# A change to a kernel

A Trainium2 kernel in raw Bass for eight cores. Each change is traced through the code before it is run; then its result is given, and at the end why.

## The inputs

From the reference program:

~~~python
D_MODEL = 1024
BATCH = 8
SEQ = 2048
DEPTH = 1
CHUNK = 64
MEM_LEN = 256
Q_BLOCK = 128
EPS = 1e-6
RET_HEADS = 4
RET_DK = D_MODEL // RET_HEADS
RET_DV = 2 * RET_DK
RET_THETA_BASE = 10000.0
DIFF_HEADS = 8
DIFF_DK = D_MODEL // (2 * DIFF_HEADS)
DIFF_DV = 2 * DIFF_DK
ROPE_THETA = 500000.0
ROT_DIM = DIFF_DK // 4
LAMBDA_INIT_SCALE = 0.1
MEM_HEADS = 4
MEM_DH = D_MODEL // MEM_HEADS
D_FF = 2816
N_BRANCHES = 3
RET_QK_W = RET_HEADS * RET_DK
RET_V_W = RET_HEADS * RET_DV
DIFF_QK_W = DIFF_HEADS * 2 * DIFF_DK
DIFF_V_W = DIFF_HEADS * DIFF_DV
MEM_Q_W = MEM_HEADS * MEM_DH
GATE_W = N_BRANCHES * D_MODEL
IN_SPLITS = (RET_QK_W, RET_QK_W, RET_V_W, RET_V_W, DIFF_QK_W, DIFF_QK_W, DIFF_V_W, MEM_Q_W, GATE_W)
D_IN = int(sum(IN_SPLITS))
IN_OFFSETS = tuple(int(o) for o in np.cumsum(IN_SPLITS)[:-1])
def setup_inputs(seed: int = 0) -> dict:
    key = jax.random.key(seed)
    ks = jax.random.split(key, 32)
    f32 = jnp.float32
    L = DEPTH
    def w(k, shape, fan_in):
        return jax.random.normal(k, shape, f32) * (fan_in ** -0.5)
    def gain(k, shape):
        return 1.0 + 0.05 * jax.random.normal(k, shape, f32)
    offset = jax.random.randint(ks[2], (BATCH, 1), 0, 64) * CHUNK
    positions = (offset + jnp.arange(SEQ)[None, :]).astype(jnp.int32)
    return {
        "x": jax.random.normal(ks[0], (BATCH, SEQ, D_MODEL), f32),
        "mem": jax.random.normal(ks[1], (BATCH, MEM_LEN, D_MODEL), f32),
        "positions": positions,
        "ffn1_norm": gain(ks[3], (L, D_MODEL)),
        "ffn1_w_gate": w(ks[4], (L, D_MODEL, D_FF), D_MODEL),
        "ffn1_w_up": w(ks[5], (L, D_MODEL, D_FF), D_MODEL),
        "ffn1_w_down": w(ks[6], (L, D_FF, D_MODEL), D_FF),
        "mix_norm": gain(ks[7], (L, D_MODEL)),
        "w_in": w(ks[8], (L, D_MODEL, D_IN), D_MODEL),
        "b_gate": 0.01 * jax.random.normal(ks[9], (L, GATE_W), f32),
        "ret_w_o": w(ks[10], (L, RET_V_W, D_MODEL), RET_V_W),
        "diff_q_norm": gain(ks[11], (L, DIFF_DK)),
        "diff_k_norm": gain(ks[12], (L, DIFF_DK)),
        "diff_lambda_q1": LAMBDA_INIT_SCALE * jax.random.normal(ks[13], (L, DIFF_DK), f32),
        "diff_lambda_k1": LAMBDA_INIT_SCALE * jax.random.normal(ks[14], (L, DIFF_DK), f32),
        "diff_lambda_q2": LAMBDA_INIT_SCALE * jax.random.normal(ks[15], (L, DIFF_DK), f32),
        "diff_lambda_k2": LAMBDA_INIT_SCALE * jax.random.normal(ks[16], (L, DIFF_DK), f32),
        "diff_subln": gain(ks[17], (L, DIFF_DV)),
        "diff_w_o": w(ks[18], (L, DIFF_V_W, D_MODEL), DIFF_V_W),
        "mem_norm": gain(ks[19], (L, D_MODEL)),
        "mem_w_kv": w(ks[20], (L, D_MODEL, 2 * MEM_Q_W), D_MODEL),
        "mem_q_norm": gain(ks[21], (L, MEM_DH)),
        "mem_k_norm": gain(ks[22], (L, MEM_DH)),
        "mem_w_o": w(ks[23], (L, MEM_Q_W, D_MODEL), MEM_Q_W),
        "w_out": w(ks[24], (L, D_MODEL, D_MODEL), D_MODEL),
        "ffn2_norm": gain(ks[25], (L, D_MODEL)),
        "ffn2_w_gate": w(ks[26], (L, D_MODEL, D_FF), D_MODEL),
        "ffn2_w_up": w(ks[27], (L, D_MODEL, D_FF), D_MODEL),
        "ffn2_w_down": w(ks[28], (L, D_FF, D_MODEL), D_FF),
        "final_norm": gain(ks[29], (L, D_MODEL)),
    }
~~~

## The kernel

This version passes the check below. Parts that the changes do not touch are left out, as marked.

~~~python
import math
import numpy as np
from contextlib import ExitStack
import concourse.bass as bass
import concourse.mybir as mybir
from concourse.bass_utils import run_bass_kernel_spmd
F32 = mybir.dt.float32
BF16 = mybir.dt.bfloat16
I32 = mybir.dt.int32
AF = mybir.ActivationFunctionType
ALU = mybir.AluOpType
AX = mybir.AxisListType
S = 2048
D = 1024
NT = 16
NB = 4
NG = 11
EPS = 1e-6
SLOT = 4096
TWO_PI = 2.0 * math.pi
RET_H = 4
FCH = (4, 4, 4, 4, 4, 2)
OFF_RQ, OFF_RK, OFF_RV, OFF_RG = 0, 1024, 2048, 4096
OFF_DQ, OFF_DK, OFF_DV, OFF_MQ, OFF_GATE = 6144, 7168, 8192, 9216, 10240
COL_FFN1, COL_MIX, COL_FFN2, COL_MEMN, COL_BG, COL_SUBLN = 0, 8, 16, 24, 32, 56
# ... lines 26 to 28 left out
def _kmaj(m):
    k, n = m.shape
    return np.ascontiguousarray(m.reshape(k // 128, 128, n).transpose(1, 0, 2))
def _cols(v):
    return np.ascontiguousarray(v.reshape(-1, 128).T)
def _prep_weights(inp):
    out = {}
    for tag in ("ffn1", "ffn2"):
# ... lines 37 to 49 left out
        gu = np.empty((128, 2, 8, 256), np.float32)
# ... lines 51 to 81 left out
    out["mem_q"] = mq.reshape(2, 128, 4096)
    mkv = inp["mem_w_kv"][0]
    kv = np.empty((4, 128, 8, 512), np.float32)
    for g in range(4):
# ... lines 86 to 105 stand in the diff
        _cols(inp["diff_subln"][0]),
    ]
    out["cols"] = np.ascontiguousarray(np.concatenate(cols, axis=1))
# ... lines 109 to 116 left out
def _prep_consts():
# ... lines 118 to 122 left out
    cc = np.empty((128, 3 * RET_H), np.float64)
    for h, g in enumerate(gam):
        lg = math.log(g)
        ci = i[None, :]
        ei = i[:, None]
# ... lines 128 to 134 stand in the diff
    ret_inv = (1.0 / (np.float32(10000.0) ** np.linspace(0.0, 1.0, 128, dtype=np.float32))).astype(np.float32)
    rope_inv = (1.0 / (np.float32(500000.0) ** (np.arange(0, 16, 2, dtype=np.float32) / np.float32(16)))).astype(np.float32)
    c["ret_inv"] = ret_inv.reshape(128, 1)
    c["rope_inv"] = np.ascontiguousarray(np.broadcast_to(rope_inv[None, :], (128, 8))).astype(np.float32)
# ... lines 139 to 142 left out
class Tick:
    def __init__(self, sem):
        self.sem = sem
        self.n = 0
    def on(self, ins):
# ... lines 148 to 154 stand in the diff
def sem_at(K, slot_count):
    slot, count = slot_count
    return K.s_w[slot], 16 * count
# ... lines 158 to 160 left out
def norm_act(act, K, m):
    for t in range(NT):
        if m == 0:
            act.wait_ge(K.s_x[t // 4], 16)
# ... lines 165 to 167 left out
    act.wait_ge(K.n_ms, m + 1)
    act.activation(K.rs16[:], K.rs16[:], AF.Sqrt).then_inc(K.n_sq, 1)
    act.wait_ge(K.n_rs, m + 1)
    for t in range(NT):
        if t >= 2:
            act.wait_ge(K.n_tr, 16 * m + t - 1)
        act.activation(K.xn[t % 2], K.X[:, t, :], AF.Copy, scale=K.rs16[:, t:t + 1]).then_inc(K.n_xn, 1)
# ... lines 175 to 199 left out
def ffn_views(K, f, g):
# ... lines 201 to 204 left out
    else:
        gu = K.fslots[K.wplan[("f", f, g, "g")][0]][:, 0:4096].rearrange("p (a k c) -> p a k c", a=2, k=8)
# ... lines 207 to 209 left out
def ffn_pe(pe, K, f):
    cnt, oc = 88 * f, 192 * f
    for g in range(6):
# ... lines 213 to 215 left out
        for tb in range(NB):
            tbs = slice(tb * 512, (tb + 1) * 512)
# ... lines 218 to 235 left out
            for t4 in range(4):
                t = tb * 4 + t4
                for nh in range(2):
# ... lines 239 to 243 left out
                    ins.then_inc(K.f_dn, 1)
                    oc += 1
def ffn_act(act, K, f):
    for cnt in range(88 * f, 88 * (f + 1)):
        act.wait_ge(K.f_gate, cnt + 1)
        if cnt >= 2:
            act.wait_ge(K.f_mul, cnt - 1)
        act.activation(K.SG[cnt % 2], K.ps[cnt % 2], AF.Silu).then_inc(K.f_silu, 1)
def ffn_dve(dve, K, f):
    cnt, oc = 88 * f, 192 * f
    for g in range(6):
        for tb in range(NB):
            for c in range(FCH[g]):
                dve.wait_ge(K.f_silu, cnt + 1)
                dve.wait_ge(K.f_up, cnt + 1)
                dve.tensor_tensor(K.AT[g % 2][:, c, tb * 512:(tb + 1) * 512], K.SG[cnt % 2], K.ps[2 + cnt % 2],
                                  ALU.mult).then_inc(K.f_mul, 1)
                cnt += 1
            for t4 in range(4):
                t = tb * 4 + t4
                for nh in range(2):
                    xs = K.X[:, t, nh * 512:(nh + 1) * 512]
                    dve.wait_ge(K.f_dn, oc + 1)
# ... lines 267 to 365 stand in the diff
    c2 = TWO_PI - c1
    lim = math.pi - 1e-6
    rs = K.rs
    rs.on(dve.tensor_scalar(t1, src, inv, shift * inv + 0.5, ALU.mult, ALU.add))
# ... lines 370 to 395 left out
    sp.dma_start(out=K.r_ang.bitcast(I32), in_=K.dr["pos_rep"]).then_inc(K.s_c4, 16)
# ... lines 397 to 413 left out
def ret_pe(pe, K, h):
    qkey, vkey, gkey = K.wplan[("r", h, "qk")], K.wplan[("r", h, "v")], K.wplan[("r", h, "g")]
    wqk = K.slots[qkey[0]][:, :].rearrange("p (k j c) -> p k j c", k=8, j=4)
    wv = K.slots[vkey[0]][:, :].rearrange("p (k n) -> p k n", k=8)
    wg = K.slots[gkey[0]][:, :].rearrange("p (k n) -> p k n", k=8)
    ps, psb = K.ps, K.psb
# ... lines 420 to 426 left out
    for tb in range(NB):
        hb = 4 * h + tb
        tbs = slice(tb * 512, (tb + 1) * 512)
# ... lines 430 to 439 left out
        for ci in range(4):
# ... lines 441 to 451 left out
        for ci in range(4):
# ... lines 453 to 463 left out
        for ci in range(4):
# ... lines 465 to 472 left out
        for ci in range(4):
            n = tb * 4 + ci
            G = 16 * h + n
# ... lines 476 to 504 left out
def ret_act(act, K, h):
# ... lines 506 to 511 left out
    for tb in range(NB):
        hb = 4 * h + tb
        for ci in range(4):
            act.wait_ge(K.r_v, 4 * hb + ci + 1)
            act.activation(K.VTOK[:, ci, :], K.ps[2 if ci % 2 == 0 else 6], AF.Copy).then_inc(K.r_vc, 1)
        for ci in range(4):
            act.wait_ge(K.r_g, 4 * hb + ci + 1)
            if ci == 0 and hb > 0:
                act.wait_ge(K.r_rob, 4 * hb)
            act.activation(K.SGt[:, ci, :], K.ps[3 if ci % 2 == 0 else 6], AF.Silu).then_inc(K.r_sg, 1)
        for ci in range(4):
            n = tb * 4 + ci
            G = 16 * h + n
            if n < 15:
                for c in range(2):
                    act.wait_ge(K.r_sf, 2 * (15 * h + n) + c + 1)
                    if c == 0:
                        act.wait_ge(K.r_o, G + 1)
                    act.activation(K.Sbf[:, c, :], K.Sf[:, c, :], AF.Copy).then_inc(K.r_sbf, 1)
            act.wait_ge(K.r_o, G + 1)
            if ci == 0:
                act.wait_ge(K.r_rope, 12 * (hb + 1))
# ... lines 534 to 542 stand in the diff
def ret_dve(dve, K, h):
    ps = K.ps
    g128 = float(K.gamma128[h])
    rp = K.rope_n
    for tb in range(NB):
        hb = 4 * h + tb
        tbs = slice(tb * 512, (tb + 1) * 512)
        C, Sn = K.TABC[:, tbs], K.TABS[:, tbs]
        T1, T2 = K.rT1, ps[7]
        if h == 0 and tb == 0:
            dve.wait_ge(K.s_c6, 16)
            dve.wait_ge(K.s_c7, 16)
        if hb > 0:
            dve.wait_ge(K.r_bt, 16 * h + max(4 * tb - 1, 0))
            dve.wait_ge(K.r_sq.sem, 16 * h + 4 * tb)
        for (b0, dst, scale) in ((0, K.QT, 1.0), (4, K.KT, 1.0 / 16.0)):
            pe_, po_ = ps[b0], ps[b0 + 1]
            dve.wait_ge(K.r_qk, 4 * hb + (2 if b0 == 0 else 4))
# ... lines 561 to 571 left out
        for ci in range(4):
            dve.wait_ge(K.r_ktr, 4 * hb + ci + 1)
            dve.tensor_scalar(K.KTOK[:, ci, :], K.psb[4][:, 0:256], K.rdec[:, 8 + h:9 + h], None,
                              ALU.mult).then_inc(K.r_ktok, 1)
        for ci in range(4):
            n = tb * 4 + ci
            G = 16 * h + n
            dve.wait_ge(K.r_sc, G + 1)
            dve.tensor_tensor(K.SCT, ps[5][:, 0:128], K.dmask[:, h, :], ALU.mult).then_inc(K.r_sct, 1)
            if n < 15:
                for c in range(2):
                    q = 2 * (15 * h + n) + c
                    dve.wait_ge(K.r_st, q + 1)
                    if n == 0:
                        if h > 0:
                            dve.wait_ge(K.r_sbf, 30 * h)
                        dve.tensor_copy(K.Sf[:, c, :], ps[c]).then_inc(K.r_sf, 1)
                    else:
# ... lines 590 to 616 stand in the diff
    rs = K.rs
    dve.wait_ge(K.s_c2, 16)
    dve.memset(K.VTd[:, :, :, 128:130], 1.0)
    dve.memset(K.neghalf, -0.5)
    pr = K.small[:, 64:128]
    for i, (a_, b_) in enumerate(((0, 64), (128, 192))):
        rs.on(dve.tensor_tensor(pr, K.rep[:, REP_LAM + a_:REP_LAM + a_ + 64], K.rep[:, REP_LAM + b_:REP_LAM + b_ + 64], ALU.mult))
        dve.wait_ge(rs.sem, rs.n)
        rs.on(dve.reduce_sum(K.small[:, 1 + i:2 + i], pr, AX.X))
        dve.wait_ge(rs.sem, rs.n)
# ... lines 627 to 655 left out
DSTEPS = [(hh, qb, kt) for hh in range(2) for qb in range(NB) for kt in range(4 * (qb + 1))]
# ... lines 657 to 660 left out
    return sum(1 for (hh, qb, kt) in DSTEPS[:i] if kt >= 4 * qb)
# ... lines 662 to 665 left out
def diff_pe(pe, K, gi):
    ps, psb = K.ps, K.psb
    qkey, vkey = K.wplan[("d", gi, "qk")], K.wplan[("d", gi, "v")]
    wqk = K.slots[qkey[0]][:, :].rearrange("p (k n) -> p k n", k=8)
    wv = K.slots[vkey[0]][:, 0:2048].rearrange("p (k n) -> p k n", k=8)
# ... lines 671 to 704 left out
    def scores(i):
        hh, qb, kt = DSTEPS[i]
# ... lines 707 to 729 left out
    for i, (hh, qb, kt) in enumerate(DSTEPS):
# ... lines 731 to 754 left out
    ps, psb = K.ps, K.psb
# ... lines 756 to 776 left out
    for i, (hh, qb, kt) in enumerate(DSTEPS):
# ... lines 778 to 785 left out
def diff_dve(dve, K, gi):
    ps = K.ps
# ... lines 788 to 796 left out
    def stats(t):
        u = 16 * gi + t
        ss = K.small[:, 8 + 8 * (t % 2):16 + 8 * (t % 2)]
# ... lines 800 to 806 left out
    for t in range(NT):
        u = 16 * gi + t
        ss = K.small[:, 8 + 8 * (t % 2):16 + 8 * (t % 2)]
# ... lines 810 to 837 left out
    def finish_first(b):
        fin = 8 * gi + b
        hh, qb = divmod(b, 4)
# ... lines 841 to 868 left out
        dve.scalar_tensor_tensor(MS, MS, 1.0 / 128.0, EL, ALU.mult, ALU.add).then_inc(K.d_fms, 1)
# ... lines 870 to 876 left out
    def finish_third(b):
        fin = 8 * gi + b
        hh, qb = divmod(b, 4)
        dve.wait_ge(K.d_otr, fin + 1)
        dve.tensor_scalar(K.BT[:, 2 * gi + hh, qb * 512:(qb + 1) * 512], K.psb[7][:, 0:512],
                          K.cols[:, COL_SUBLN:COL_SUBLN + 1], 0.8, ALU.mult, ALU.mult).then_inc(K.d_out, 1)
    for b in range(8):
        finish_first(b)
# ... lines 885 to 898 stand in the diff
        if t > 0:
            pool.wait_ge(K.d_pow, 16 * gi + t)
# ... lines 901 to 909 stand in the diff
        if c0 >= 0:
            pool.wait_ge(K.d_exp, NSTEP * gi + i + 1)
            if i == 0:
                pool.wait_ge(K.d_pow, 16 * (gi + 1))
# ... lines 914 to 937 left out
        sp.dma_start(out=K.mWK, in_=K.dr["mem"][mt * 128:(mt + 1) * 128, :]).then_inc(K.s_mem, 16)
def mem_pe(pe, K):
    ps, psb = K.ps, K.psb
# ... lines 941 to 947 left out
    for g in range(4):
        key = K.wplan[("m", "kv", g)]
        wv = K.slots[key[0]][:, :].rearrange("p (k n) -> p k n", k=8)
# ... lines 951 to 969 left out
    for half in range(2):
        key = K.wplan[("m", "q", half)]
        wv = K.slots[key[0]][:, :].rearrange("p (k n) -> p k n", k=8)
# ... lines 973 to 1001 left out
        for hh in range(2):
# ... lines 1003 to 1025 left out
def mem_act(act, K):
    ps, psb = K.ps, K.psb
    sm = K.small[:, 24:25]
    for mt in range(2):
        act.wait_ge(K.s_mem, 16 * (mt + 1))
        act.activation(K.mSQ, K.mWK, AF.Square, accum_out=sm).then_inc(K.m_ss, 1)
# ... lines 1032 to 1036 left out
        act.activation(K.mQB, K.mWK, AF.Copy, scale=sm).then_inc(K.m_xn, 1)
# ... lines 1038 to 1052 left out
    for half in range(2):
# ... lines 1054 to 1087 left out
def mem_dve(dve, K):
    ps, psb = K.ps, K.psb
    sm = K.small[:, 24:25]
# ... lines 1091 to 1122 left out
    for half in range(2):
# ... lines 1124 to 1132 left out
        for b in range(8):
            a = half * 8 + b
            hh, qb = divmod(b, 4)
            h = half * 2 + hh
            dve.wait_ge(K.m_rcp, a + 1)
            for c in range(2):
# ... lines 1139 to 1150 stand in the diff
        sp.wait_ge(K.o_y, t + 1)
        sp.dma_start(out=K.y_d[t * 128:(t + 1) * 128, :], in_=K.OB[t % 2]).then_inc(K.s_y[t % 2], 16)
    sp.wait_ge(K.s_y[0], 16 * 8)
    sp.wait_ge(K.s_y[1], 16 * 8)
def final_act(act, K):
# ... lines 1156 to 1158 left out
    act.wait_ge(K.n_ms, 4)
    act.activation(K.rs16[:], K.rs16[:], AF.Sqrt).then_inc(K.n_sq, 1)
def final_dve(dve, K):
    dve.wait_ge(K.n_ss.sem, 64)
    dve.tensor_scalar(K.rs16[:], K.ss16[:], 1.0 / D, EPS, ALU.mult, ALU.add).then_inc(K.n_ms, 1)
    dve.wait_ge(K.n_sq, 4)
    dve.reciprocal(K.rs16[:], K.rs16[:]).then_inc(K.n_rs, 1)
    dve.wait_ge(K.n_rs, 4)
# ... lines 1167 to 1172 left out
def init_sp(sp, K):
    sp.dma_start(out=K.cols[:], in_=K.dr["cols"]).then_inc(K.s_c1, 16)
    sp.dma_start(out=K.rep[:], in_=K.dr["rep"]).then_inc(K.s_c2, 16)
    for q in range(4):
        sp.dma_start(out=K.X[:, q * 4:(q + 1) * 4, :],
                     in_=K.x_d[q * 512:(q + 1) * 512, :].rearrange("(t p) d -> p t d", p=128)).then_inc(K.s_x[q], 16)
    sp.dma_start(out=K.retinv[:], in_=K.dr["ret_inv"]).then_inc(K.s_c5, 16)
    sp.dma_start(out=K.rdec[:], in_=K.dr["rdec"]).then_inc(K.s_c6, 16)
# ... lines 1181 to 1224 stand in the diff
    K.dr = {}
    def din(name, shape, dt=F32):
        K.dr[name] = nc.dram_tensor(name, list(shape), dt, kind="ExternalInput").ap()
        return K.dr[name]
    K.x_d = din("x", [S, D])
    din("mem", [256, D])
    din("pos_rep", [128, S], I32)
# ... lines 1232 to 1240 stand in the diff
            return es.enter_context(nc.sbuf_tensor("sb_" + name, list(shape), dt))
        K.X = sb("X", [128, NT, D])
        K.HT = sb("HT", [128, 8, S], BF16)
        slot_t = [sb(f"slot{i}", [128, SLOT], BF16) for i in range(4)]
        K.ident = sb("ident", [128, 128], BF16)
        K.ones = sb("ones", [128, 128], BF16)
        K.cols = sb("cols", [128, NCOLS])
        K.rep = sb("rep", [128, NREP])
        K.ss16 = sb("ss16", [128, NT])
        K.rs16 = sb("rs16", [128, NT])
        arena = sb("arena", [128, (72 * 1024 + 512) // 4])
        K.small = sb("small", [128, 136])
        K.rdec = sb("rdec", [128, 12])
        K.retinv = sb("retinv", [128, 1])
        K.ropeinv = sb("ropeinv", [128, 8])
        K.dmask = sb("dmask", [128, RET_H, 128])
        psum = es.enter_context(nc.psum_tensor("ps", [128, 8, 512], F32))
        psum_b = psum.bitcast(BF16)
        K.ps = [psum[:, i, :] for i in range(8)]
        K.ps2 = [psum[:, 2 * i:2 * i + 2, :] for i in range(2)]
        K.psb = [psum_b[:, i, :] for i in range(8)]
# ... lines 1262 to 1266 left out
        def cf(off, shape):
            n = int(np.prod(shape[1:]))
            return shaped(arena[:, off // 4:off // 4 + n], shape)
        def cb(off, shape):
            n = int(np.prod(shape[1:]))
            return shaped(arena_b[:, off // 2:off // 2 + n], shape)
        K.slots = [s[:, :] for s in slot_t]
        K.junk = cb(0, [128, 1024])
        K.xn = [cb(2048, [128, 1024]), cb(4096, [128, 1024])]
        K.AT = [cb(8192 + i * 16384, [128, 4, S]) for i in range(2)]
        K.SG = [cf(40960 + i * 2048, [128, 512]) for i in range(2)]
        K.fslots = K.slots + [cb(45056 + i * 8192, [128, SLOT]) for i in range(3)]
        K.OB = [cf(4096 + i * 4096, [128, 1024]) for i in range(2)]
# ... lines 1280 to 1286 stand in the diff
        K.r_t1 = cf(r0 + 16384, [128, S])
        K.r_t2 = cf(r0 + 24576, [128, S])
        K.r_ang = cf(r0 + 32768, [128, S])
        K.QT = cb(r0 + 16384, [128, 2, 512])
        K.KT = cb(r0 + 18432, [128, 2, 512])
        K.KTOK = cb(r0 + 20480, [128, 4, 256])
        K.VTOK = cb(r0 + 22528, [128, 4, 512])
        K.SGt = cb(r0 + 26624, [128, 4, 512])
        K.Sf = cf(r0 + 30720, [128, 2, 512])
        K.Sbf = cb(r0 + 34816, [128, 2, 512])
        K.SCT = cb(r0 + 36864, [128, 128])
        K.RO = [cb(r0 + 37120, [128, 512]), cb(r0 + 38144, [128, 512])]
        K.rT1 = cf(r0 + 39168, [128, 512])
        K.QKT = cb(r0, [128, 4, S])
        K.VTd = cb(r0 + 16384, [128, 4160]).rearrange("p (t h d) -> p t h d", t=16, h=2)
        K.PT = [cb(r0 + 24704 + i * 2048, [128, 2, 512]) for i in range(3)]
        K.RA = cf(r0 + 24704, [128, 128])
        K.RB = cf(r0 + 24704 + 512, [128, 128])
        K.SQ = [cf(r0 + 30848 + i * 2048, [128, 512]) for i in range(2)]
        K.QKf = cf(r0 + 34944, [128, 512])
        K.QKb = [cb(r0 + 36992 + i * 1024, [128, 512]) for i in range(2)]
        K.AB = K.QKb[0]
        K.CG = cf(r0 + 39040, [128, 16, 32])
        K.neghalf = cf(r0 + 41088, [128, 8])
        K.SG2 = K.dmask[:].rearrange("p h c -> p (h c)").rearrange("p (t c) -> p t c", t=16)
        K.DS8 = cf(r0 + 30848, [128, 16, 8])
        K.DC8 = cf(r0 + 30848 + 512, [128, 16, 8])
        K.d_a = cf(r0 + 32896, [128, 16, 8])
        K.d_t1 = cf(r0 + 32896 + 512, [128, 16, 8])
        K.d_t2 = cf(r0 + 32896 + 1024, [128, 16, 8])
        K.d_pi = cf(r0 + 32896 + 1536, [128, 16]).bitcast(I32)
        K.d_pf = cf(r0 + 32896 + 1600, [128, 16])
        K.MQT = cb(r0, [128, 4, S])
        K.MKT = cb(r0 + 16384, [128, 8, 256])
        K.MV = cb(r0 + 20480, [128, 2, 1024])
        K.MNT = cb(r0 + 24576, [128, 8, 256])
        K.PTm = [cb(r0 + 28672 + m * 1024, [128, 512]) for m in range(2)]
        K.mWK = cf(r0 + 30720, [128, 1024])
        K.mSQ = cf(r0 + 34816, [128, 1024])
        K.mQB = cb(r0 + 38912, [128, 1024])
        def sem(name):
            return es.enter_context(nc.semaphore(name))
# ... lines 1329 to 1338 stand in the diff
             "d_lexp d_sin d_qk d_v d_vc d_sqr d_red d_ms d_pow d_nrm d_rope d_tr d_tc d_sc d_exp d_msk d_pv "
             "d_sub d_fms d_fpow d_ab d_otr d_out").split())
        (K.m_xn, K.m_tr, K.m_mnt, K.m_kv, K.m_nrm, K.m_mv, K.m_gn, K.m_kc, K.m_ktr, K.m_q, K.m_qc, K.m_qtr, K.m_exp,
         K.m_sc, K.m_pv, K.m_out, K.m_ss, K.m_ms, K.m_sq, K.m_rs, K.m_sqr, K.m_red, K.m_var, K.m_rec, K.m_sqt, K.m_ln,
         K.m_rcp) = (sems[x] for x in (
             "m_xn m_tr m_mnt m_kv m_nrm m_mv m_gn m_kc m_ktr m_q m_qc m_qtr m_exp m_sc m_pv m_out m_ss m_ms m_sq "
             "m_rs m_sqr m_red m_var m_rec m_sqt m_ln m_rcp").split())
        (K.s_c0, K.s_c1, K.s_c2, K.s_c3, K.s_c4, K.s_c5, K.s_c6, K.s_c7, K.s_c8, K.s_c9) = (sems[f"s_c{i}"] for i in range(10))
        K.s_mem, K.o_y, K.s_bar = sems["s_mem"], sems["o_y"], sems["s_bar"]
        K.s_x = [sem(f"s_x{q}") for q in range(4)]
        K.s_w = [sem(f"s_w{i}") for i in range(7)]
        K.s_y = [sem(f"s_y{i}") for i in range(2)]
        K.n_ss = Tick(sem("n_ss"))
        K.r_sq = Tick(sem("r_sq"))
        K.rope_n = Tick(sem("r_rope"))
        K.r_rope = K.rope_n.sem
        K.rs = Tick(sem("rs_step"))
        K.dd = Tick(sem("d_step"))
        K.rs_marks = (14, 27, 31, 46, 59)
        block = es.enter_context(nc.Block())
        @block.tensor
        def _(pe):
# ... lines 1361 to 1367 left out
            for pair in range(2):
                ret_pe(pe, K, 2 * pair)
                ret_pe(pe, K, 2 * pair + 1)
                barrier(pe, K, 5 + 2 * pair)
                apply_pe(pe, K, pair)
                barrier(pe, K, 6 + 2 * pair)
# ... lines 1374 to 1376 left out
            barrier(pe, K, 10)
            apply_pe(pe, K, 2)
            barrier(pe, K, 11)
# ... lines 1380 to 1385 stand in the diff
            ffn_pe(pe, K, 1)
            barrier(pe, K, 15)
        @block.scalar
        def _(act):
# ... lines 1390 to 1397 left out
            for pair in range(2):
                ret_act(act, K, 2 * pair)
                ret_act(act, K, 2 * pair + 1)
                barrier(act, K, 5 + 2 * pair)
                apply_act(act, K, pair)
                barrier(act, K, 6 + 2 * pair)
# ... lines 1404 to 1416 left out
            ffn_act(act, K, 1)
            barrier(act, K, 15)
            final_act(act, K)
        @block.vector
        def _(dve):
            dve.memset(K.ones[:], 1.0)
            norm_dve(dve, K, 0)
            barrier(dve, K, 1)
            ffn_dve(dve, K, 0)
            barrier(dve, K, 2)
            norm_dve(dve, K, 1)
            barrier(dve, K, 3)
            rtab_dve(dve, K)
            barrier(dve, K, 4)
            for pair in range(2):
                ret_dve(dve, K, 2 * pair)
                ret_dve(dve, K, 2 * pair + 1)
                barrier(dve, K, 5 + 2 * pair)
                apply_dve(dve, K, pair)
                barrier(dve, K, 6 + 2 * pair)
# ... lines 1437 to 1440 left out
            barrier(dve, K, 10)
            apply_dve(dve, K, 2)
            barrier(dve, K, 11)
# ... lines 1444 to 1449 stand in the diff
            ffn_dve(dve, K, 1)
            barrier(dve, K, 15)
            final_dve(dve, K)
# ... lines 1453 to 1487 stand in the diff
            dtab_sp(sp, K)
# ... lines 1489 to 1495 stand in the diff
_CACHE = {}
def kernel(**inputs):
    inp = {k: np.asarray(v) for k, v in inputs.items()}
# ... lines 1499 to 1522 left out
    return out.astype(np.float32, copy=False)
~~~

## The check

Each version is built for the chip and then run in the instruction-level simulator with its race detector on. The run must end, and the outputs must be finite and agree with the reference within bounds. A version can fail by a data race, a semaphore race, a deadlock, NaN or inf, wrong values, a read of memory that it has not written, or a refusal by the build. The simulator fills memory that was never written with NaN and refuses most reads of bytes that still belong to an earlier tile.

## Change 1, to the kernel above

~~~diff
--- before.py
+++ after.py
@@ -86,20 +86,22 @@
         kv[g] = _kmaj(mkv[:, g * 512:(g + 1) * 512])
     out["mem_kv"] = kv.reshape(4, 128, 4096)
     wo_list = [inp["ret_w_o"][0][0:1024], inp["ret_w_o"][0][1024:2048], inp["diff_w_o"][0], inp["mem_w_o"][0]]
-    gidx = [0, 0, 1, 2]
-    ap_w = np.empty((4, 8, 128, 2, 8, 128), np.float32)
-    for a in range(4):
+    ap0 = np.empty((4, 128, 2, 8, 128), np.float32)
+    for dc in range(8):
+        ap0[dc // 2, :, dc % 2] = _kmaj(wo_list[0][:, dc * 128:(dc + 1) * 128])
+    out["app_r0"] = ap0.reshape(4, 128, 2048)
+    ap_w = np.empty((3, 8, 128, 2, 8, 128), np.float32)
+    for a in range(3):
         for dc in range(8):
-            ap_w[a, dc, :, 0] = _kmaj(wo_list[a][:, dc * 128:(dc + 1) * 128])
-            gc = OFF_GATE + gidx[a] * 1024 + dc * 128
+            ap_w[a, dc, :, 0] = _kmaj(wo_list[a + 1][:, dc * 128:(dc + 1) * 128])
+            gc = OFF_GATE + a * 1024 + dc * 128
             ap_w[a, dc, :, 1] = _kmaj(w_in[:, gc: gc + 128])
-    out["app_w"] = ap_w.reshape(4, 8, 128, 2048)
+    out["app_w"] = ap_w.reshape(3, 8, 128, 2048)
     wout = inp["w_out"][0]
-    wo2 = np.empty((2, 2, 128, 4, 512), np.float32)
-    for half in range(2):
-        for nh in range(2):
-            wo2[half, nh] = _kmaj(wout[half * 512:(half + 1) * 512, nh * 512:(nh + 1) * 512])
-    out["w_out"] = wo2.reshape(2, 2, 128, 2048)
+    wo2 = np.empty((2, 128, 8, 512), np.float32)
+    for nh in range(2):
+        wo2[nh] = _kmaj(wout[:, nh * 512:(nh + 1) * 512])
+    out["w_out"] = wo2.reshape(2, 128, 4096)
     cols = [
         _cols(inp["ffn1_norm"][0]), _cols(inp["mix_norm"][0]), _cols(inp["ffn2_norm"][0]),
         _cols(inp["mem_norm"][0]), _cols(inp["b_gate"][0]),
@@ -128,7 +130,7 @@
         mask = (np.floor(ei / 64) <= np.floor(ci / 64))
         dm[h] = np.exp(lg * (np.abs(ci - ei) - (ci + 1.0))) * mask
         cc[:, h] = np.exp(lg * (i + 1.0))
-        cc[:, RET_H + h] = np.exp(2 * lg * (i + 1.0)) / 512.0
+        cc[:, RET_H + h] = EPS * np.exp(-2 * lg * (i + 1.0))
         cc[:, 2 * RET_H + h] = np.exp(lg * (127.0 - i))
     c["dmask"] = np.ascontiguousarray(dm.transpose(1, 0, 2)).astype(np.float32)
     c["rdec"] = cc.astype(np.float32)
@@ -148,7 +150,7 @@
         ins.then_inc(self.sem, 1)
         self.n += 1
         return self.n
-BAR_ENGINES = 5
+BAR_ENGINES = 4
 def barrier(eng, K, idx):
     eng.drain().then_inc(K.s_bar, 1)
     eng.wait_ge(K.s_bar, BAR_ENGINES * idx)
@@ -267,99 +269,153 @@
                     dve.scalar_tensor_tensor(xs, K.ps[4 + oc % 3], 0.5, xs, ALU.mult, ALU.add).then_inc(K.f_add, 1)
                     oc += 1
 def ffn_pool(pool, K, f):
-    tag = ("ffn1", "ffn2")[f]
-    loads = K.ffn_loads
-    for i, (g, kind) in enumerate(loads):
-        slot, count = K.wplan[("f", f, g, kind)]
-        if i >= 7:
-            pg, pkind = loads[i - 7]
-            if pkind == "g":
-                pool.wait_ge(K.f_gate, 88 * f + 16 * (pg + 1))
-            elif pkind == "u":
-                pool.wait_ge(K.f_up, 88 * f + 16 * (pg + 1))
+    for i, (g, kind) in enumerate(K.ffn_loads):
+        if f == 1 and i == 4:
+            pool.wait_ge(K.a_out, 32)
+        load(pool, K, ("f", f, g, kind))
+def loaded_use_ends(K, key):
+    kind = key[0]
+    if kind == "f":
+        f, g, part = key[1:]
+        if part == "g" and g < 5:
+            return K.f_gate, 88 * f + 16 * (g + 1)
+        if part in "gu":
+            return K.f_up, 88 * f + (16 * (g + 1) if g < 5 else 88)
+        return K.f_dn, 192 * f + 32 * (g + 1)
+    if kind == "r":
+        return {"qk": K.r_qk, "v": K.r_v, "g": K.r_g}[key[2]], 16 * (key[1] + 1)
+    if kind == "a0":
+        return K.a_br, 8 * (key[1] + 1)
+    if kind == "a":
+        return K.a_gate, 32 * (key[1] - 1) + 4 * (key[2] + 1)
+    if kind == "o":
+        return K.a_out, 31 + key[1]
+    if kind == "d":
+        return (K.d_qk if key[2] == "qk" else K.d_v), 16 * (key[1] + 1)
+    if key[1] == "kv":
+        return K.m_kv, 2 * (key[2] + 1)
+    return K.m_q, 16 * (key[2] + 1)
+def load_source(K, key):
+    kind = key[0]
+    if kind == "f":
+        f, g, part = key[1:]
+        tag = ("ffn1_", "ffn2_")[f]
+        return K.dr[tag + part + "4"][g] if g < 5 else K.dr[tag + ("gu" if part == "g" else "dn")]
+    if kind == "a0":
+        return K.dr["app_r0"][key[1]]
+    if kind == "a":
+        return K.dr["app_w"][key[1] - 1, key[2]]
+    if kind == "o":
+        return K.dr["w_out"][key[1]]
+    name = {"r": "ret_", "d": "diff_", "m": "mem_"}[kind]
+    if kind == "m":
+        return K.dr[name + key[1]][key[2]]
+    return K.dr[name + key[2]][key[1]]
+def load(pool, K, key):
+    slot, count = K.wplan[key]
+    if key in K.wbefore:
+        pool.wait_ge(*loaded_use_ends(K, K.wbefore[key]))
+    src = load_source(K, key)
+    pool.dma_start(out=K.fslots[slot][:, 0:src.shape[1]], in_=src, max_dma_last_dim=2048).then_inc(K.s_w[slot], 16)
+def apply_pe(pe, K, a):
+    for dc in range(8):
+        key = ("a0", dc // 2) if a == 0 else ("a", a, dc)
+        wv = K.slots[K.wplan[key][0]][:, 0:2048].rearrange("p (a k c) -> p a k c", a=2, k=8)
+        pe.wait_ge(*sem_at(K, K.wplan[key]))
+        for tb in range(NB):
+            u = dc * 4 + tb
+            tbs = slice(tb * 512, (tb + 1) * 512)
+            if u >= 2:
+                pe.wait_ge(K.a_t, 32 * a + u - 1)
+            for k in range(8):
+                ins = pe.matmul(K.ps[u % 2], wv[:, dc % 2 if a == 0 else 0, k, :], K.BT[:, k, tbs], start=k == 0, stop=k == 7)
+            ins.then_inc(K.a_br, 1)
+            if a > 0:
+                if u >= 2:
+                    pe.wait_ge(K.a_sig, 32 * (a - 1) + u - 1)
+                for k in range(8):
+                    ins = pe.matmul(K.ps[2 + u % 2], wv[:, 1, k, :], K.HT[:, k, tbs], start=k == 0, stop=k == 7)
+                ins.then_inc(K.a_gate, 1)
+def apply_act(act, K, a):
+    if a == 0:
+        act.wait_ge(K.s_xs, 64)
+    for u in range(32):
+        dc, tb = divmod(u, 4)
+        tbs = slice(tb * 512, (tb + 1) * 512)
+        if a == 0:
+            act.wait_ge(K.a_br, u + 1)
+            act.activation(K.SUM[:, dc, tbs], K.ps[u % 2], AF.Copy).then_inc(K.a_t, 1)
+            continue
+        bcol = COL_BG + (a - 1) * 8 + dc
+        act.wait_ge(K.a_gate, 32 * (a - 1) + u + 1)
+        if u >= 2:
+            if a == 1:
+                act.wait_ge(K.a_acc, u - 1)
             else:
-                pool.wait_ge(K.f_dn, 192 * f + 32 * (pg + 1))
-        if g < 5:
-            src = K.dr[tag + "_" + kind + "4"][g]
+                act.wait_ge(K.a_t, 32 * a + u - 1)
+        act.activation(K.SGa[u % 2], K.ps[2 + u % 2], AF.Sigmoid, bias=K.cols[:, bcol:bcol + 1]).then_inc(K.a_sig, 1)
+def apply_dve(dve, K, a):
+    if a == 0:
+        return
+    def second(u):
+        dc, tb = divmod(u, 4)
+        tbs = slice(tb * 512, (tb + 1) * 512)
+        dve.wait_ge(K.a_t, 32 * a + u + 1)
+        if a == 1:
+            dve.wait_ge(K.a_sig, u + 1)
+            ins = dve.tensor_tensor(K.SUM[:, dc, tbs], K.TA[u % 2], K.SGa[u % 2], ALU.mult)
+        elif a == 2:
+            ins = dve.tensor_tensor(K.SUM[:, dc, tbs], K.TA[u % 2], K.SUM[:, dc, tbs], ALU.add)
         else:
-            src = K.dr[tag + ("_gu" if kind == "g" else "_dn")]
-        n = src.shape[1]
-        pool.dma_start(out=K.fslots[slot][:, 0:n], in_=src, max_dma_last_dim=2048).then_inc(K.s_w[slot], 16)
-def apply_pe(pe, K, a):
-    cnt, oc = 32 * a, 64 * a
-    for half in range(2):
-        for dcl in range(4):
-            dc = half * 4 + dcl
-            key = K.wplan[("a", a, dc)]
-            wv = K.slots[key[0]][:, 0:2048].rearrange("p (a k c) -> p a k c", a=2, k=8)
-            pe.wait_ge(*sem_at(K, key))
-            for tb in range(NB):
-                tbs = slice(tb * 512, (tb + 1) * 512)
-                if cnt - 32 * a >= 2:
-                    pe.wait_ge(K.a_mul, cnt - 1)
-                for k in range(8):
-                    ins = pe.matmul(K.ps[cnt % 2], wv[:, 0, k, :], K.BT[:, k, tbs], start=k == 0, stop=k == 7)
-                ins.then_inc(K.a_br, 1)
-                if cnt - 32 * a >= 2:
-                    pe.wait_ge(K.a_sig, cnt - 1)
-                for k in range(8):
-                    ins = pe.matmul(K.ps[2 + cnt % 2], wv[:, 1, k, :], K.HT[:, k, tbs], start=k == 0, stop=k == 7)
-                ins.then_inc(K.a_gate, 1)
-                cnt += 1
-        pe.wait_ge(K.a_mul, cnt)
+            ins = dve.tensor_tensor(K.MT[:, dc, tbs], K.TA[u % 2], K.SUM[:, dc, tbs], ALU.add)
+        ins.then_inc(K.a_acc, 1)
+    for u in range(32):
+        dc, tb = divmod(u, 4)
+        dve.wait_ge(K.a_br, 32 * a + u + 1)
+        if u >= 2:
+            dve.wait_ge(K.a_acc, 32 * (a - 1) + u - 1)
+        if a == 1:
+            ins = dve.tensor_tensor(K.TA[u % 2], K.SUM[:, dc, tb * 512:(tb + 1) * 512], K.ps[u % 2], ALU.add)
+        else:
+            dve.wait_ge(K.a_sig, 32 * (a - 1) + u + 1)
+            ins = dve.tensor_tensor(K.TA[u % 2], K.SGa[u % 2], K.ps[u % 2], ALU.mult)
+        ins.then_inc(K.a_t, 1)
+        if u >= 1:
+            second(u - 1)
+    second(31)
+def spill_sp(sp, K):
+    for q in range(4):
+        sp.dma_start(out=K.xs_d[q * 512:(q + 1) * 512, :].rearrange("(t p) d -> p t d", p=128),
+                     in_=K.X[:, q * 4:(q + 1) * 4, :]).then_inc(K.s_xs, 16)
+def refill_sp(sp, K):
+    sp.wait_ge(K.s_xs, 64)
+    for q in range(4):
+        sp.wait_ge(K.a_acc, 64 + 8 * (q + 1))
+        sp.dma_start(out=K.X[:, q * 4:(q + 1) * 4, :],
+                     in_=K.xs_d[q * 512:(q + 1) * 512, :].rearrange("(t p) d -> p t d", p=128)).then_inc(K.s_x[q], 16)
+def out_pe(pe, K):
+    for t in range(NT):
         for nh in range(2):
-            key = K.wplan[("o", a, half, nh)]
-            wv = K.slots[key[0]][:, 0:2048].rearrange("p (k n) -> p k n", k=4)
-            pe.wait_ge(*sem_at(K, key))
-            for t in range(NT):
-                if oc - 64 * a >= 2:
-                    pe.wait_ge(K.a_add, oc - 1)
-                for k in range(4):
-                    ins = pe.matmul(K.ps[4 + oc % 2], K.MTh[:, k, t * 128:(t + 1) * 128], wv[:, k, :],
-                                    start=k == 0, stop=k == 3)
-                ins.then_inc(K.a_out, 1)
-                oc += 1
-def apply_act(act, K, a):
-    gidx = (0, 0, 1, 2)[a]
-    for i in range(32):
-        cnt = 32 * a + i
-        bcol = COL_BG + gidx * 8 + i // 4
-        act.wait_ge(K.a_gate, cnt + 1)
-        if i >= 2:
-            act.wait_ge(K.a_mul, cnt - 1)
-        act.activation(K.SGa[cnt % 2], K.ps[2 + cnt % 2], AF.Sigmoid, bias=K.cols[:, bcol:bcol + 1]).then_inc(K.a_sig, 1)
-def apply_dve(dve, K, a):
-    cnt, oc = 32 * a, 64 * a
-    for half in range(2):
-        for dcl in range(4):
-            for tb in range(NB):
-                dve.wait_ge(K.a_sig, cnt + 1)
-                dve.wait_ge(K.a_br, cnt + 1)
-                dve.tensor_tensor(K.MTh[:, dcl, tb * 512:(tb + 1) * 512], K.SGa[cnt % 2], K.ps[cnt % 2],
-                                  ALU.mult).then_inc(K.a_mul, 1)
-                cnt += 1
+            key = ("o", nh)
+            wv = K.slots[K.wplan[key][0]][:, :].rearrange("p (k n) -> p k n", k=8)
+            oc = 2 * t + nh
+            if t == 0:
+                pe.wait_ge(*sem_at(K, K.wplan[key]))
+            if oc == 0:
+                pe.wait_ge(K.a_acc, 96)
+            if oc >= 3:
+                pe.wait_ge(K.a_add, oc - 2)
+            for k in range(8):
+                ins = pe.matmul(K.ps[4 + oc % 3], K.MT[:, k, t * 128:(t + 1) * 128], wv[:, k, :], start=k == 0, stop=k == 7)
+            ins.then_inc(K.a_out, 1)
+def out_dve(dve, K):
+    for t in range(NT):
+        dve.wait_ge(K.s_x[t // 4], 32)
         for nh in range(2):
-            for t in range(NT):
-                xs = K.X[:, t, nh * 512:(nh + 1) * 512]
-                dve.wait_ge(K.a_out, oc + 1)
-                dve.tensor_tensor(xs, xs, K.ps[4 + oc % 2], ALU.add).then_inc(K.a_add, 1)
-                oc += 1
-def apply_pool(pool, K, a):
-    for i in range(12):
-        half, j = divmod(i, 6)
-        if i >= 4:
-            phalf, pj = divmod(i - 4, 6)
-            if pj < 4:
-                pool.wait_ge(K.a_gate, 32 * a + 4 * (phalf * 4 + pj + 1))
-            else:
-                pool.wait_ge(K.a_out, 64 * a + 16 * (phalf * 2 + pj - 4 + 1))
-        if j < 4:
-            slot, count = K.wplan[("a", a, half * 4 + j)]
-            src = K.dr["app_w"][a, half * 4 + j]
-        else:
-            slot, count = K.wplan[("o", a, half, j - 4)]
-            src = K.dr["w_out"][half, j - 4]
-        pool.dma_start(out=K.slots[slot][:, 0:2048], in_=src, max_dma_last_dim=2048).then_inc(K.s_w[slot], 16)
+            oc = 2 * t + nh
+            xs = K.X[:, t, nh * 512:(nh + 1) * 512]
+            dve.wait_ge(K.a_out, oc + 1)
+            dve.tensor_tensor(xs, xs, K.ps[4 + oc % 3], ALU.add).then_inc(K.a_add, 1)
 def range_sin_dve(dve, K, src, shift, t1, t2, t2i):
     inv = 1.0 / TWO_PI
     c1 = 6.28125
@@ -534,9 +590,7 @@
             if G > 0:
                 act.wait_ge(K.r_rob, G)
                 act.wait_ge(K.r_sq.sem, G)
-            K.r_sq.on(act.activation(K.rT1, K.ps[6], AF.Square, accum_out=K.small[:, 4:5]))
-            act.wait_ge(K.r_var, 2 * G + 2)
-            act.activation(K.small[:, 5:6], K.small[:, 5:6], AF.Sqrt).then_inc(K.r_sqrt, 1)
+            K.r_sq.on(act.activation(K.rT1, K.ps[6], AF.Square, scale=512.0 ** -0.5, accum_out=K.small[:, 4:5]))
             if n > 0:
                 bt_copy(G - 1)
     bt_copy(16 * h + 15)
@@ -590,27 +644,23 @@
                         dve.wait_ge(K.r_sbf, q - 1)
                         dve.scalar_tensor_tensor(K.Sf[:, c, :], K.Sf[:, c, :], g128, ps[c], ALU.mult,
                                                  ALU.add).then_inc(K.r_sf, 1)
-            sm = K.small[:, 5:6]
-            dve.wait_ge(K.r_sq.sem, G + 1)
-            if G > 0:
-                dve.wait_ge(K.r_rob, G)
-            dve.tensor_tensor(sm, K.small[:, 4:5], K.rdec[:, 4 + h:5 + h], ALU.mult).then_inc(K.r_var, 1)
-            dve.wait_ge(K.r_var, 2 * G + 1)
-            dve.tensor_scalar(sm, sm, EPS, None, ALU.add).then_inc(K.r_var, 1)
-            dve.wait_ge(K.r_sqrt, G + 1)
-            dve.reciprocal(sm, sm).then_inc(K.r_rf, 1)
-            dve.wait_ge(K.r_rf, 2 * G + 1)
-            dve.tensor_tensor(sm, sm, K.rdec[:, h:h + 1], ALU.mult).then_inc(K.r_rf, 1)
-            dve.wait_ge(K.r_rf, 2 * G + 2)
+            dve.wait_ge(K.r_rf, G + 1)
             if G >= 2:
                 dve.wait_ge(K.r_rot, G - 1)
-            dve.scalar_tensor_tensor(K.RO[G % 2], ps[6], sm, K.SGt[:, ci, :], ALU.mult, ALU.mult).then_inc(K.r_rob, 1)
+            dve.scalar_tensor_tensor(K.RO[G % 2], ps[6], K.small[:, 5:6], K.SGt[:, ci, :], ALU.mult, ALU.mult).then_inc(K.r_rob, 1)
 def ret_pool(pool, K, h):
     for kind in ("qk", "v", "g"):
-        slot, count = K.wplan[("r", h, kind)]
-        if h % 2 == 1 and kind != "qk":
-            pool.wait_ge(K.r_qk if kind == "v" else K.r_v, 16 * h)
-        pool.dma_start(out=K.slots[slot], in_=K.dr["ret_" + kind][h], max_dma_last_dim=2048).then_inc(K.s_w[slot], 16)
+        load(pool, K, ("r", h, kind))
+    for n in range(16):
+        G = 16 * h + n
+        pool.wait_ge(K.r_sq.sem, G + 1)
+        if G > 0:
+            pool.wait_ge(K.r_rob, G)
+        else:
+            pool.wait_ge(K.s_c6, 16)
+        pool.tensor_tensor(K.small[:, 5:6], K.small[:, 4:5], K.rdec[:, 4 + h:5 + h], ALU.add).then_inc(K.r_var, 1)
+        pool.wait_ge(K.r_var, G + 1)
+        pool.tensor_tensor(K.small[:, 5:6], K.small[:, 5:6], K.neghalf[:, 0:1], ALU.pow).then_inc(K.r_rf, 1)
 def dtab_sp(sp, K):
     sp.dma_start(out=K.d_pi, in_=K.dr["pos_tok"]).then_inc(K.s_c8, 16)
 def dtab_dve(dve, K):
@@ -885,14 +935,11 @@
         finish_second(b)
         finish_third(b)
 def diff_pool(pool, K, gi):
-    def load(g):
-        for kind in ("qk", "v"):
-            slot, count = K.wplan[("d", g, kind)]
-            n = 4096 if kind == "qk" else 2048
-            pool.dma_start(out=K.slots[slot][:, 0:n], in_=K.dr["diff_" + kind][g], max_dma_last_dim=2048).then_inc(K.s_w[slot], 16)
     if gi == 0:
-        load(0)
-        load(1)
+        load(pool, K, ("d", 0, "qk"))
+        load(pool, K, ("d", 0, "v"))
+        load(pool, K, ("d", 1, "qk"))
+        load(pool, K, ("d", 1, "v"))
     for t in range(NT):
         ss = K.small[:, 8 + 8 * (t % 2):16 + 8 * (t % 2)]
         pool.wait_ge(K.d_ms, 16 * gi + t + 1)
@@ -901,9 +948,8 @@
         elif gi > 0:
             pool.wait_ge(K.d_fpow, 8 * gi)
         pool.tensor_tensor(ss, ss, K.neghalf, ALU.pow).then_inc(K.d_pow, 1)
-    if gi < 2:
-        pool.wait_ge(K.d_v, 16 * (gi + 1))
-        load(gi + 2)
+    for key in ((("d", gi + 2, "qk"), ("d", gi + 2, "v")) if gi < 2 else (("a", 2, 2 * gi - 4), ("a", 2, 2 * gi - 3))):
+        load(pool, K, key)
     ended = 0
     for i, (hh, qb, kt) in enumerate(DSTEPS):
         c0 = (kt - 4 * qb) * 128
@@ -1139,12 +1185,8 @@
                 dve.tensor_tensor(K.BT[:, h * 2 + c, qb * 512:(qb + 1) * 512], ps[5 + c], K.mSQ[:, 0:512],
                                   ALU.mult).then_inc(K.m_out, 1)
 def mem_pool(pool, K):
-    for i in range(6):
-        kind, g = ("kv", i) if i < 4 else ("q", i - 4)
-        slot, count = K.wplan[("m", kind, g)]
-        if i >= 4:
-            pool.wait_ge(K.m_kv, 2 * (i - 4 + 1))
-        pool.dma_start(out=K.slots[slot], in_=K.dr["mem_" + kind][g], max_dma_last_dim=2048).then_inc(K.s_w[slot], 16)
+    for key in [("m", "kv", i) for i in range(4)] + [("m", "q", i) for i in range(2)]:
+        load(pool, K, key)
 def final_sp(sp, K):
     sp.dma_start(out=K.FIN, in_=K.dr["fin"]).then_inc(K.s_c3, 16)
     for t in range(NT):
@@ -1181,44 +1223,37 @@
     sp.dma_start(out=K.dmask[:].rearrange("p h c -> p (h c)"), in_=K.dr["dmask"]).then_inc(K.s_c7, 16)
     sp.dma_start(out=K.ropeinv[:], in_=K.dr["rope_inv"]).then_inc(K.s_c9, 16)
 SEMS = (
-    "n_ms n_sq n_rs n_xn n_tr n_ht f_gate f_up f_silu f_mul f_dn f_add a_br a_gate a_sig a_mul a_out a_add "
-    "rt_sin r_qk r_v r_vc r_g r_sg r_ktr r_ktok r_sc r_sct r_st r_sf r_sbf r_o r_var r_sqrt r_rf r_rob r_rot r_bt "
+    "n_ms n_sq n_rs n_xn n_tr n_ht f_gate f_up f_silu f_mul f_dn f_add a_br a_gate a_sig a_t a_acc a_out a_add s_xs "
+    "rt_sin r_qk r_v r_vc r_g r_sg r_ktr r_ktok r_sc r_sct r_st r_sf r_sbf r_o r_var r_rf r_rob r_rot r_bt "
     "d_lexp d_sin d_qk d_v d_vc d_sqr d_red d_ms d_pow d_nrm d_rope d_tr d_tc d_sc d_exp d_msk d_pv "
     "d_sub d_fms d_fpow d_ab d_otr d_out "
     "m_xn m_tr m_mnt m_kv m_nrm m_mv m_gn m_kc m_ktr m_q m_qc m_qtr m_exp m_sc m_pv m_out m_ss m_ms m_sq m_rs m_sqr "
     "m_red m_var m_rec m_sqt m_ln m_rcp o_y s_bar s_c0 s_c1 s_c2 s_c3 s_c4 s_c5 s_c6 s_c7 s_c8 s_c9 s_mem"
 ).split()
 def plan_loads():
-    plan, used = {}, [0] * 7
+    plan, before, used, key_in = {}, {}, [0] * 7, [None] * 7
     ffn = [(g, kind) for g in range(6) for kind in (("g", "u", "d") if g < 5 else ("g", "d"))]
     def place(key, slot):
+        if key_in[slot] is not None:
+            before[key] = key_in[slot]
+        key_in[slot] = key
         used[slot] += 1
         plan[key] = (slot, used[slot])
     for i, (g, kind) in enumerate(ffn):
         place(("f", 0, g, kind), i % 7)
-    def place_apply(a):
-        for i in range(12):
-            half, j = divmod(i, 6)
-            place(("a", a, half * 4 + j) if j < 4 else ("o", a, half, j - 4), i % 4)
+    mid = []
     for pair in range(2):
-        i = 0
-        for hh in range(2):
-            for kind in ("qk", "v", "g"):
-                place(("r", pair * 2 + hh, kind), i % 4)
-                i += 1
-        place_apply(pair)
-    i = 0
-    for gi in range(4):
-        for kind in ("qk", "v"):
-            place(("d", gi, kind), i % 4)
-            i += 1
-    place_apply(2)
-    for i in range(6):
-        place(("m", "kv", i) if i < 4 else ("m", "q", i - 4), i % 4)
-    place_apply(3)
+        mid += [("r", pair * 2 + hh, kind) for hh in range(2) for kind in ("qk", "v", "g")]
+        mid += [("a0", i) for i in range(4)] if pair == 0 else [("a", 1, dc) for dc in range(8)]
+    mid += [("d", gi, kind) for gi in range(4) for kind in ("qk", "v")]
+    mid += [("a", 2, dc) for dc in range(8)]
+    mid += [("m", "kv", i) for i in range(4)] + [("m", "q", i) for i in range(2)]
+    mid += [("a", 3, dc) for dc in range(8)] + [("o", nh) for nh in range(2)]
+    for i, key in enumerate(mid):
+        place(key, i % 4)
     for i, (g, kind) in enumerate(ffn):
         place(("f", 1, g, kind), i % 7)
-    return plan, ffn
+    return plan, before, ffn
 def build_program(wshapes):
     nc = bass.Bass("TRN2", target_bir_lowering=False)
     K = Ctx()
@@ -1232,9 +1267,10 @@
     din("pos_tok", [128, NT], I32)
     for k, shp in wshapes.items():
         din(k, shp)
+    K.xs_d = nc.dram_tensor("xs", [S, D], F32, kind="Internal").ap()
     K.y_d = nc.dram_tensor("y", [S, D], F32, kind="ExternalOutput").ap()
     K.gamma128 = _prep_consts()["gamma128"]
-    K.wplan, K.ffn_loads = plan_loads()
+    K.wplan, K.wbefore, K.ffn_loads = plan_loads()
     es = ExitStack()
     with es:
         def sb(name, shape, dt=F32):
@@ -1280,7 +1316,9 @@
         K.FIN = cf(12288, [128, 1024])
         K.BT = cb(0, [128, 8, S])
         r0 = 32768
-        K.MTh = cb(r0 + 16384, [128, 4, S])
+        K.SUM = K.X[:].rearrange("p t d -> p (t d)").rearrange("p (k s) -> p k s", k=8)
+        K.MT = cb(r0, [128, 8, S])
+        K.TA = [cf(r0 + 36864 + i * 2048, [128, 512]) for i in range(2)]
         K.SGa = [cf(r0 + 32768 + i * 2048, [128, 512]) for i in range(2)]
         K.TABC = cf(r0, [128, S])
         K.TABS = cf(r0 + 8192, [128, S])
@@ -1329,10 +1367,10 @@
         sems = {name: sem(name) for name in SEMS}
         (K.n_ms, K.n_sq, K.n_rs, K.n_xn, K.n_tr, K.n_ht) = (sems[x] for x in "n_ms n_sq n_rs n_xn n_tr n_ht".split())
         (K.f_gate, K.f_up, K.f_silu, K.f_mul, K.f_dn, K.f_add) = (sems[x] for x in "f_gate f_up f_silu f_mul f_dn f_add".split())
-        (K.a_br, K.a_gate, K.a_sig, K.a_mul, K.a_out, K.a_add) = (sems[x] for x in "a_br a_gate a_sig a_mul a_out a_add".split())
+        (K.a_br, K.a_gate, K.a_sig, K.a_t, K.a_acc, K.a_out, K.a_add, K.s_xs) = (sems[x] for x in "a_br a_gate a_sig a_t a_acc a_out a_add s_xs".split())
         (K.rt_sin, K.r_qk, K.r_v, K.r_vc, K.r_g, K.r_sg, K.r_ktr, K.r_ktok, K.r_sc, K.r_sct, K.r_st, K.r_sf, K.r_sbf,
-         K.r_o, K.r_var, K.r_sqrt, K.r_rf, K.r_rob, K.r_rot, K.r_bt) = (sems[x] for x in (
-             "rt_sin r_qk r_v r_vc r_g r_sg r_ktr r_ktok r_sc r_sct r_st r_sf r_sbf r_o r_var r_sqrt r_rf r_rob "
+         K.r_o, K.r_var, K.r_rf, K.r_rob, K.r_rot, K.r_bt) = (sems[x] for x in (
+             "rt_sin r_qk r_v r_vc r_g r_sg r_ktr r_ktok r_sc r_sct r_st r_sf r_sbf r_o r_var r_rf r_rob "
              "r_rot r_bt").split())
         (K.d_lexp, K.d_sin, K.d_qk, K.d_v, K.d_vc, K.d_sqr, K.d_red, K.d_ms, K.d_pow, K.d_nrm, K.d_rope, K.d_tr, K.d_tc,
          K.d_sc, K.d_exp, K.d_msk, K.d_pv, K.d_sub, K.d_fms, K.d_fpow, K.d_ab, K.d_otr, K.d_out) = (sems[x] for x in (
@@ -1380,6 +1418,7 @@
             mem_pe(pe, K)
             barrier(pe, K, 12)
             apply_pe(pe, K, 3)
+            out_pe(pe, K)
             barrier(pe, K, 13)
             norm_pe(pe, K, 2)
             barrier(pe, K, 14)
@@ -1444,6 +1483,7 @@
             mem_dve(dve, K)
             barrier(dve, K, 12)
             apply_dve(dve, K, 3)
+            out_dve(dve, K)
             barrier(dve, K, 13)
             norm_dve(dve, K, 2)
             barrier(dve, K, 14)
@@ -1453,35 +1493,29 @@
         @block.gpsimd
         def _(pool):
             pool.dma_start(out=K.ident[:], in_=K.dr["ident"]).then_inc(K.s_c0, 16)
-            barrier(pool, K, 1)
             ffn_pool(pool, K, 0)
-            barrier(pool, K, 2)
-            barrier(pool, K, 3)
-            barrier(pool, K, 4)
             for pair in range(2):
                 ret_pool(pool, K, 2 * pair)
                 ret_pool(pool, K, 2 * pair + 1)
-                barrier(pool, K, 5 + 2 * pair)
-                apply_pool(pool, K, pair)
-                barrier(pool, K, 6 + 2 * pair)
-            barrier(pool, K, 9)
+                for key in [("a0", i) for i in range(4)] if pair == 0 else [("a", 1, dc) for dc in range(8)]:
+                    load(pool, K, key)
             for gi in range(4):
                 diff_pool(pool, K, gi)
-            barrier(pool, K, 10)
-            apply_pool(pool, K, 2)
-            barrier(pool, K, 11)
+            for dc in range(4, 8):
+                load(pool, K, ("a", 2, dc))
             mem_pool(pool, K)
-            barrier(pool, K, 12)
-            apply_pool(pool, K, 3)
-            barrier(pool, K, 13)
-            barrier(pool, K, 14)
+            for dc in range(8):
+                load(pool, K, ("a", 3, dc))
+            for nh in range(2):
+                load(pool, K, ("o", nh))
             ffn_pool(pool, K, 1)
-            barrier(pool, K, 15)
         @block.sync
         def _(sp):
             init_sp(sp, K)
-            for i in range(1, 4):
-                barrier(sp, K, i)
+            barrier(sp, K, 1)
+            barrier(sp, K, 2)
+            spill_sp(sp, K)
+            barrier(sp, K, 3)
             rtab_sp(sp, K)
             for i in range(4, 9):
                 barrier(sp, K, i)
@@ -1489,7 +1523,9 @@
             for i in range(9, 12):
                 barrier(sp, K, i)
             mem_sp(sp, K)
-            for i in range(12, 16):
+            barrier(sp, K, 12)
+            refill_sp(sp, K)
+            for i in range(13, 16):
                 barrier(sp, K, i)
             final_sp(sp, K)
     return nc
~~~

### Trace

Step 1. Hunks in order.
- Weights: `app_r0` [4,128,2048], `app_w` [3,8,128,2048], `w_out` [2,128,4096].
- Constants: `rdec` columns 4..7 become `EPS * np.exp(-2 * lg * (i + 1.0))`.
- `BAR_ENGINES` 5 to 4.
- `ffn_pool`, the generic `load`, `loaded_use_ends`; apply phases rewritten over `SUM`, `TA`, `SGa`, `MT`, banks 0..3; `out_pe`/`out_dve` on banks 4..6; spill and refill of `X` through `xs_d`.
- `ret_act`: scaled Square, no Sqrt. `ret_dve`: statistics removed. `ret_pool`: an add and a `pow` on `small[:, 5:6]`, `rdec`, `neghalf[:, 0:1]`.
- `diff_pool`, `mem_pool`: loads through `load`.
- Semaphores, `plan_loads`, the `xs` tensor, views, block bodies.

Step 2. Weight shapes. `ap0[dc // 2, :, dc % 2]` is [128,8,128], matching `_kmaj` of a 1024x128 slice; `apply_pe` reads `wv[:, dc % 2 if a == 0 else 0, k, :]`. The three gate groups are now `a * 1024`, and `bcol` uses `a - 1`. `w_out` rows of 4096 fill one slot. These agree.

Step 3. Barriers. The Pool body has no `barrier` left, and four engines remain, each to index 15. SP counts 1, 2, 3, 4..8, 9..11, 12, 13..15. The count fits; what Pool loses must be replaced by its own waits.

Step 4. Slot plan. `mid` gives r0 slots 0,1,2; r1 slots 3,0,1; a0 slots 2,3,0,1; r2 slots 2,3,0. `load` waits for the last user's semaphore: r1's `v` in slot 0 waits `r_qk >= 16` for r0. The diff keys begin at index 24 (slot 0), `("a",2,0)` at 32 after `("d",2,"qk")`, waiting `d_qk >= 48` in gi=2. That follows its score statistics, so no cycle shows. For FFN2, entry 4 waits `a_out >= 32`; by then every matmul has read `MT` (32768..65536), and its chain finished the uses of `SGa` and `TA`. Slots 4..6 (45056..69632) are free then.

Step 5. Spill and SUM. `SUM` is `X`; `apply_act` waits `s_xs >= 64` before overwriting. At refill, q=0 waits `a_acc >= 72`: a=3 has ended u=0..7, dc 0 and 1, which are exactly 4096 columns of `X`, t=0..3. For q=3 the wait is 96. `out_dve` waits `s_x >= 32`. Since `a_acc` rises in DVE completion order, the ranges are closed.

Step 6. Apply loops. At a=1, u=0: PE gives `a_br` 33; DVE writes `TA[0]`, `a_t` 33; `second(0)` waits `a_sig >= 1`, writes SUM. u=2: PE waits `a_t >= 33`, ACT waits `a_acc >= 1`. a=3, u=31: `a_acc` reaches 96, which `out_pe` awaits. At a=2, ACT waits `a_t >= 64 + u - 1`, the reader of `SGa`. Banks alternate behind these waits; no gap found.

Step 7. Ordering of the new Pool statistic. Pool waits `r_sq.sem >= G + 1`, adds `small[4]` and `rdec`, bumps `r_var`, waits `r_var >= G + 1`, does the pow, bumps `r_rf`. DVE waits `r_rf >= G + 1`, then writes `RO` and bumps `r_rob`. ACT's next Square waits `r_rob >= G` for its own G. For G=0, 1 and 63 the counts match. All of these operands are SBUF [128,1], so Pool's lack of PSUM access, which the Trainium skill's PSUM page states, is not an issue; `tensor_tensor` with `ALU.pow` on Pool is the form `diff_pool` uses with `neghalf`.

Step 8. The algebra. The old factor was exp(lg(i+1)) / sqrt(sumsq·exp(2lg(i+1))/512 + EPS). Dividing through gives 1/sqrt(sumsq/512 + EPS·exp(-2lg(i+1))). The new scale and the new column agree with that, provided the exponent is -0.5.

Step 9. Who writes `K.neghalf` before `ret_pool` reads it? The printed write is `dve.memset(K.neghalf, -0.5)`, beside `dve.memset(K.VTd[:, :, :, 128:130], 1.0)` and the lambda products, in the diff-table code that follows `ret_pool` and `dtab_sp`. That DVE code belongs after the retention pairs. No hunk adds an earlier memset.

Step 10. What do those bytes hold during retention? `K.neghalf = cf(r0 + 41088, [128, 8])` covers r0+41088..41120. `K.rT1 = cf(r0 + 39168, [128, 512])` covers r0+39168..41216. Element 480 of `rT1` is at 39168 + 1920 = 41088. So `neghalf[:, 0:1]` is `rT1[:, 480]`. Even an earlier memset would be overwritten there by `act.activation(K.rT1, K.ps[6], AF.Square, scale=512.0 ** -0.5, ...)`, which finishes just before Pool's read.

Step 11. Is it a race or an unwritten read? The Square's completion increments `r_sq`, which Pool awaits; the next Square waits for `r_rob`, after `r_rf`. DVE's rope use of `T1` in the next block follows its own wait on `r_rf`. The bytes are written and ordered, so neither arises. The exponent is simply o[480]²/512, a nonnegative number, instead of -0.5.

Step 12. Size of the result. The `pow` base is mean(o²) plus a small term. `ps[6]` is not yet multiplied by exp(lg(i+1)), and `dmask` carries exp(lg(|c-e| - (c+1))). The gamma lines are left out. With the usual largest decay of 31/32, row 127 is enlarged by about exp(4) = 57; an output deviation near 4 becomes about 230. The base is then near 5e4 and the exponent near 100, so fp32 overflows; an exponent above about 8 suffices. At 63/64 the deviation is near 42, the base near 1800, and large samples still pass the limit of about 12. Overflow gives inf in `small[:, 5:6]`, then inf in `RO`, and mixed infinities in the branch projection give NaN. Slower decays would only give wrong finite values.

Step 13. Weighing. One certain fault: the exponent column is aliased by `rT1` and never holds -0.5 during retention. It is ordered, so the race detector should not stop the run. Many rows of the fast-decaying head should overflow, so inf and NaN are expected before a plain value comparison; finite wrong values are the second candidate, depending on unseen gammas.

Verdict before the run: it produces NaN or inf (chance of passing: 3 in 100).

### Result

The version produced NaN or inf.

~~~text
NonfiniteError: sb_small has 39 nonfinite elements, 30.46875%
~~~

## Trying a fix

Steps 9 and 10 found this fault: `neghalf[:, 0:1]` is element 480 of `rT1`, so the `pow` in `ret_pool` lacks -0.5. The 39 nonfinite elements in `sb_small` are 30.46875% of 128, fitting one column, likely `small[:, 5:6]`. A repair needs -0.5 outside `rT1`, written before retention.

~~~diff
--- before.py
+++ after.py
@@ -661,5 +661,5 @@
         pool.tensor_tensor(K.small[:, 5:6], K.small[:, 4:5], K.rdec[:, 4 + h:5 + h], ALU.add).then_inc(K.r_var, 1)
         pool.wait_ge(K.r_var, G + 1)
-        pool.tensor_tensor(K.small[:, 5:6], K.small[:, 5:6], K.neghalf[:, 0:1], ALU.pow).then_inc(K.r_rf, 1)
+        pool.tensor_tensor(K.small[:, 5:6], K.small[:, 5:6], K.small[:, 64:65], ALU.pow).then_inc(K.r_rf, 1)
 def dtab_sp(sp, K):
     sp.dma_start(out=K.d_pi, in_=K.dr["pos_tok"]).then_inc(K.s_c8, 16)
@@ -1467,4 +1467,5 @@
             barrier(dve, K, 3)
             rtab_dve(dve, K)
+            dve.memset(K.small[:, 64:65], -0.5)
             barrier(dve, K, 4)
             for pair in range(2):
~~~

The exponent now lies in `small[:, 64:65]`, clear of the arena. The drain of barrier 4 orders its memset before ACT's first Square, and Pool waits for that Square through `r_sq`. The later scratch `pr` reuses the column only after DVE has waited for the last `r_rf`. No space or count changes. The remaining risks are a retention use of column 64 in left-out lines and a second fault in the rewritten apply or load code that the NaN hid; both look smaller than even. Chance of passing: 80 in 100.

The patched version passed the check.

The pass confirms that a separate exponent column removes the nonfinite values, and that nothing hidden behind them fails the check; the patched version was not run on a chip. It cures the fault with no added wait, and gives up no overlap and no part of the change. ACT's barrier 4, and retention leaving column 64 alone, rest on left-out lines. The `neghalf` alias stays sound only while `rT1` is idle.

## Why change 1 failed

The rule is in the code: at each read of a constant its bytes must hold its value, so it must be written before that read, with no other write to those bytes in between.

In the passing kernel `neghalf` served `diff_pool`, with its memset in the diff-table code and `rT1` idle by then. Retention took its root through `AF.Sqrt` in `ret_act` and `reciprocal` in `ret_dve`, so it never read the alias. A chip would also take its exponent from `rT1`.

The trace in hindsight. Right outcome, right cause. Steps 9 and 10 decided it.

Step 12 is false at "about exp(4) = 57": exp(4) is 54.6. The 31/32 decay over 128 steps gives exp(4.06), about 58.

Step 12's overflow sizes rested on left-out gammas and a guessed deviation. Step 9's placement of the diff-table code also rested on left-out lines.

The failing run settles that the check met nonfinite elements in `small` before any value comparison. Its message does not say which column they stand in, or whether they are inf or NaN, so the overflow that step 12 names is inferred; the patched run bears out the wrong exponent behind it. The patched version's pass is consistent with steps 3 to 6, which found no fault in barriers, slots, refill or apply loops. Whether the branch output would have turned to NaN, as step 12 expected, no run shows.

To carry over. When a change reads an existing constant in an earlier phase, find its memset in the order of phases, and compute the byte range of its arena view against every buffer that is live in the new phase.
